# Slot budget of the shared SBUF slab tag and pacing of the SSD side work in the last z-projection loop of a fused hybrid SSD / chunk-MLP decoder step

A Trainium2 kernel in Tile, reviewed for correctness before it was run.

## The reference

~~~python
import jax, jax.numpy as jnp
from jax import lax
import numpy as np
D_MODEL = 2048
BATCH = 1
SEQ = 256
DEPTH = 1
DEC_BATCH = 8
DEC_SEQ = 4
PAST_LEN = 2048
PAGE_SIZE = 128
D_MIX = 2 * D_MODEL
D_SSD = D_MIX // 2
SSD_HEAD_DIM = 64
SSD_HEADS = D_SSD // SSD_HEAD_DIM
SSD_GROUPS = 4
SSD_STATE = 128
SSD_CHUNK = 128
CONV_W = 4
CONV_DIM = D_SSD + 2 * SSD_GROUPS * SSD_STATE
D_CM = D_MIX - D_SSD
CM_GROUPS = 16
CM_GROUP_DIM = D_CM // CM_GROUPS
CM_CHUNK = 128
D_FF = -(-(8 * D_MODEL) // (3 * 256)) * 256
D_PLE = 256
D_IN = 2 * D_SSD + 2 * SSD_GROUPS * SSD_STATE + SSD_HEADS + 2 * D_CM
EPS = 1e-6
kernel_name = "hybrid_ssd_chunkmlp_decoder_step"
def rmsnorm(x, g):
    xf = x.astype(jnp.float32)
    y = xf * lax.rsqrt(jnp.mean(xf * xf, axis=-1, keepdims=True) + EPS)
    return (y * g.astype(jnp.float32)).astype(x.dtype)
def causal_dwconv(xbc, buf, w, b):
    xp = jnp.concatenate([buf.astype(xbc.dtype), xbc], axis=1)
    y = lax.conv_general_dilated(
        xp, w[:, None, :].astype(xbc.dtype), window_strides=(1,), padding='VALID',
        dimension_numbers=('NWC', 'WIO', 'NWC'), feature_group_count=xbc.shape[-1])
    return y + b.astype(xbc.dtype), xp[:, -(CONV_W - 1):]
def ssd(x, dt, A, Bm, Cm, h0):
    b, L = x.shape[:2]
    Q = min(SSD_CHUNK, L)
    nc = L // Q
    G, Hg, P, N = SSD_GROUPS, SSD_HEADS // SSD_GROUPS, SSD_HEAD_DIM, SSD_STATE
    f32 = jnp.float32
    xr = x.astype(f32).reshape(b, nc, Q, G, Hg, P)
    dtr = dt.astype(f32).reshape(b, nc, Q, G, Hg)
    Br = Bm.astype(f32).reshape(b, nc, Q, G, N)
    Cr = Cm.astype(f32).reshape(b, nc, Q, G, N)
    acum = jnp.cumsum(dtr * A.astype(f32).reshape(G, Hg), axis=2)
    xdt = xr * dtr[..., None]
    mask = jnp.tril(jnp.ones((Q, Q), dtype=bool))[:, :, None, None]
    seg = acum[:, :, :, None] - acum[:, :, None, :]
    decay = jnp.exp(jnp.where(mask, seg, -jnp.inf))
    cb = jnp.einsum('bclgn,bcsgn->bclsg', Cr, Br)
    y_diag = jnp.einsum('bclsgh,bcsghp->bclghp', cb[..., None] * decay, xdt)
    decay_s = jnp.exp(acum[:, :, -1:] - acum)
    states = jnp.einsum('bcsgn,bcsgh,bcsghp->bcghpn', Br, decay_s, xdt)
    chunk_decay = jnp.exp(acum[:, :, -1])
    def step(h, inp):
        st, dc = inp
        return h * dc[..., None, None] + st, h
    hT, prev = lax.scan(step, h0.astype(f32).reshape(b, G, Hg, P, N),
                        (jnp.moveaxis(states, 1, 0), jnp.moveaxis(chunk_decay, 1, 0)))
    prev = jnp.moveaxis(prev, 0, 1)
    y_off = jnp.einsum('bclgn,bcghpn,bclgh->bclghp', Cr, prev, jnp.exp(acum))
    y = (y_diag + y_off).reshape(b, L, SSD_HEADS, P)
    return y, hT.reshape(b, SSD_HEADS, P, N)
def chunk_mlp(u, v, w_s, b_s):
    b, L = u.shape[:2]
    Q = min(CM_CHUNK, L)
    nc = L // Q
    w = w_s[:, :Q, :Q] * jnp.tril(jnp.ones((Q, Q), dtype=w_s.dtype))
    vr = v.reshape(b, nc, Q, CM_GROUPS, CM_GROUP_DIM)
    s = jnp.einsum('gts,bcsgd->bctgd', w, vr) + b_s[:, :Q].T[None, None, :, :, None]
    return u * s.reshape(b, L, D_CM)
def layer(h, p_l, ssm0, conv0, g_mix, w_in, conv_w, conv_b, dt_bias, a_log, d_skip,
          g_ssd, g_cm, w_s, b_s, w_out, g_ffn, w_gate, w_up, w_down, g_pg, w_pg, w_ple):
    b, L, _ = h.shape
    n = rmsnorm(h, g_mix)
    proj = n @ w_in
    i1 = D_SSD
    i2 = i1 + CONV_DIM
    i3 = i2 + SSD_HEADS
    i4 = i3 + D_CM
    z, xbc, dt_raw, u, v = (proj[..., :i1], proj[..., i1:i2], proj[..., i2:i3],
                            proj[..., i3:i4], proj[..., i4:])
    xbc_c, conv_new = causal_dwconv(xbc, conv0, conv_w, conv_b)
    xbc_c = jax.nn.silu(xbc_c)
    gn = SSD_GROUPS * SSD_STATE
    xs = xbc_c[..., :D_SSD].reshape(b, L, SSD_HEADS, SSD_HEAD_DIM)
    Bm = xbc_c[..., D_SSD:D_SSD + gn].reshape(b, L, SSD_GROUPS, SSD_STATE)
    Cm = xbc_c[..., D_SSD + gn:].reshape(b, L, SSD_GROUPS, SSD_STATE)
    dt = jax.nn.softplus(dt_raw.astype(jnp.float32) + dt_bias.astype(jnp.float32))
    A = -jnp.exp(a_log.astype(jnp.float32))
    y, ssm_new = ssd(xs, dt, A, Bm, Cm, ssm0)
    y = y + d_skip.astype(jnp.float32)[:, None] * xs.astype(jnp.float32)
    y = y.reshape(b, L, SSD_GROUPS, D_SSD // SSD_GROUPS) * \
        jax.nn.silu(z.astype(jnp.float32)).reshape(b, L, SSD_GROUPS, D_SSD // SSD_GROUPS)
    y_ssd = rmsnorm(y, g_ssd.reshape(SSD_GROUPS, -1)).reshape(b, L, D_SSD).astype(h.dtype)
    u = jax.nn.gelu(u)
    v = rmsnorm(jax.nn.gelu(v), g_cm)
    y_cm = chunk_mlp(u, v, w_s, b_s)
    h = h + jnp.concatenate([y_ssd, y_cm.astype(h.dtype)], axis=-1) @ w_out
    f = rmsnorm(h, g_ffn)
    h = h + (jax.nn.silu(f @ w_gate) * (f @ w_up)) @ w_down
    gate = jax.nn.sigmoid(rmsnorm(h, g_pg) @ w_pg)
    h = h + (p_l @ w_ple) * gate
    return h, ssm_new, conv_new, v
def setup_inputs(seed: int = 0) -> dict:
    key = jax.random.key(seed)
    ks = iter(jax.random.split(key, 32))
    nrm = lambda shape, s=1.0: s * jax.random.normal(next(ks), shape, jnp.float32)
    gain = lambda shape: 1.0 + 0.02 * jax.random.normal(next(ks), shape, jnp.float32)
    dt0 = jnp.exp(jax.random.uniform(next(ks), (DEPTH, SSD_HEADS), jnp.float32,
                                     np.log(1e-3), np.log(1e-1)))
    return {
        "x_prompt": nrm((BATCH, SEQ, D_MODEL)),
        "x_sample": nrm((DEC_BATCH, DEC_SEQ, D_MODEL)),
        "state_ssm": nrm((DEPTH, DEC_BATCH, SSD_HEADS, SSD_HEAD_DIM, SSD_STATE), 0.1),
        "state_conv": nrm((DEPTH, DEC_BATCH, CONV_W - 1, CONV_DIM)),
        "p_prompt": nrm((DEPTH, BATCH, SEQ, D_PLE)),
        "p_sample": nrm((DEPTH, DEC_BATCH, DEC_SEQ, D_PLE)),
        "g_mix": gain((DEPTH, D_MODEL)),
        "w_in": nrm((DEPTH, D_MODEL, D_IN), D_MODEL ** -0.5),
        "conv_w": nrm((DEPTH, CONV_W, CONV_DIM), CONV_W ** -0.5),
        "conv_b": nrm((DEPTH, CONV_DIM), 0.02),
        "dt_bias": dt0 + jnp.log(-jnp.expm1(-dt0)),
        "a_log": jnp.log(jax.random.uniform(next(ks), (DEPTH, SSD_HEADS), jnp.float32, 1.0, 16.0)),
        "d_skip": gain((DEPTH, SSD_HEADS)),
        "g_ssd": gain((DEPTH, D_SSD)),
        "g_cm": gain((DEPTH, D_CM)),
        "w_s": nrm((DEPTH, CM_GROUPS, CM_CHUNK, CM_CHUNK), 0.05),
        "b_s": 1.0 + nrm((DEPTH, CM_GROUPS, CM_CHUNK), 0.1),
        "w_out": nrm((DEPTH, D_MIX, D_MODEL), D_MIX ** -0.5),
        "g_ffn": gain((DEPTH, D_MODEL)),
        "w_gate": nrm((DEPTH, D_MODEL, D_FF), D_MODEL ** -0.5),
        "w_up": nrm((DEPTH, D_MODEL, D_FF), D_MODEL ** -0.5),
        "w_down": nrm((DEPTH, D_FF, D_MODEL), D_FF ** -0.5),
        "g_pg": gain((DEPTH, D_MODEL)),
        "w_pg": nrm((DEPTH, D_MODEL, D_MODEL), D_MODEL ** -0.5),
        "w_ple": nrm((DEPTH, D_PLE, D_MODEL), D_PLE ** -0.5),
        "g_final": gain((D_MODEL,)),
    }
def reference(x_prompt, x_sample, state_ssm, state_conv, p_prompt, p_sample, g_mix, w_in,
              conv_w, conv_b, dt_bias, a_log, d_skip, g_ssd, g_cm, w_s, b_s, w_out, g_ffn,
              w_gate, w_up, w_down, g_pg, w_pg, w_ple, g_final):
    bp = x_prompt.shape[0]
    ssm_zero = jnp.zeros((bp, SSD_HEADS, SSD_HEAD_DIM, SSD_STATE), x_prompt.dtype)
    conv_zero = jnp.zeros((bp, CONV_W - 1, CONV_DIM), x_prompt.dtype)
    hp, hs = x_prompt, x_sample
    ssm_p, conv_p, ssm_s, conv_s, v_s = [], [], [], [], []
    for i in range(DEPTH):
        lw = (g_mix[i], w_in[i], conv_w[i], conv_b[i], dt_bias[i], a_log[i], d_skip[i],
              g_ssd[i], g_cm[i], w_s[i], b_s[i], w_out[i], g_ffn[i], w_gate[i], w_up[i],
              w_down[i], g_pg[i], w_pg[i], w_ple[i])
        hp, sp, cp, _ = layer(hp, p_prompt[i], ssm_zero, conv_zero, *lw)
        hs, ss, cs, vs = layer(hs, p_sample[i], state_ssm[i], state_conv[i], *lw)
        ssm_p.append(sp); conv_p.append(cp)
        ssm_s.append(ss); conv_s.append(cs); v_s.append(vs)
    y_prompt = rmsnorm(hp, g_final)
    y_sample = rmsnorm(hs, g_final)
    return (y_prompt, y_sample, jnp.stack(ssm_p), jnp.stack(conv_p),
            jnp.stack(ssm_s), jnp.stack(conv_s), jnp.stack(v_s))
_first_inputs = setup_inputs
def setup_inputs(seed=0):
    import zlib
    import numpy as np
    out = dict(_first_inputs(seed))
    spreads = {}
    factors = {'d_skip': 22.5,
     'g_ssd': 4.914,
     'g_cm': 7.684,
     'g_ffn': 5.011,
     'g_pg': 64.0,
     'g_final': 7.416,
     'b_s': 3.288}
    for name, (base, spread) in spreads.items():
        noise = np.random.default_rng([zlib.crc32(name.encode()), seed]).standard_normal(out[name].shape)
        drawn = base * np.exp(spread * noise) if base else spread * noise
        out[name] = __import__('jax').numpy.asarray(drawn.astype(out[name].dtype))
    for name, factor in factors.items():
        out[name] = (out[name] * factor).astype(out[name].dtype)
    return out
_drawn_inputs = setup_inputs
def setup_inputs(seed=0):
    import zlib
    import numpy as np
    out = dict(_drawn_inputs(seed))
    spreads = {}
    factors = {'d_skip': 8.827, 'g_cm': 7.684, 'g_pg': 64.0, 'g_final': 7.451}
    for name, (base, spread) in spreads.items():
        noise = np.random.default_rng([zlib.crc32(name.encode()), seed]).standard_normal(out[name].shape)
        drawn = base * np.exp(spread * noise) if base else spread * noise
        out[name] = __import__('jax').numpy.asarray(drawn.astype(out[name].dtype))
    for name, factor in factors.items():
        out[name] = (out[name] * factor).astype(out[name].dtype)
    return out
~~~

## The kernel before

This version deadlocked:

~~~text
DeadlockException: Deadlock detected!
Tile lo_4941 (needed by I-4943, InstTensorScalarPtr from kernel.py::111) is waiting for a slot of tag 'slab' of pool 'slabs' (bufs=36); all of that tag's slots are held by cvo_3883, ge_4621, ge_4714, ge_4818, ge_4908, hi_2103, hi_2108, hi_2113, hi_2118, hi_3171, hi_3176, hi_3181, hi_3186, hi_4149, hi_4154, hi_4159, hi_4164, hi_4925, hi_4930, hi_4935, hi_4940, lo_2104, lo_2109, lo_2114, lo_2119, lo_3172, lo_3177, lo_3182, lo_3187, lo_4150, lo_4155, lo_4160, lo_4165, lo_4926, lo_4931, lo_4936.
Tile whi_5133 (needed by I-5135, InstTensorCopy from kernel.py::129) is waiting for a slot of tag 'whi' (without tag= or offset=, a tile's tag is its name) of pool 'stream' (bufs=3); all of that tag's slots are held by whi_4977, whi_5039, whi_5101.
Tile raw_5255 (needed by I-5256, InstDMACopy from kernel.py::121) is waiting for a slot of tag 'raw' (without tag= or offset=, a tile's tag is its name) of pool 'stream' (bufs=4); all of that tag's slots are held by raw_5131, raw_5161, raw_5193, raw_5223.
If the tiles on a line above must be live at the same time, raise bufs= for their tag or give some of them another tag.
  line 783, in kernel: with tile.TileContext(nc, schedule_with_timeline_sim=True) as tc:
~~~

~~~python
import math
from contextlib import ExitStack
import numpy as np
import concourse.bass as bass
import concourse.tile as tile
from concourse import mybir
from concourse._compat import with_exitstack
F32 = mybir.dt.float32
F32R = mybir.dt.float32r
I32 = mybir.dt.int32
AF = mybir.ActivationFunctionType
ALU = mybir.AluOpType
PSUM = bass.MemoryType.PSUM
P = 128
NT = 288
KD = 16
EPS = 1e-6
AHEAD = 120
SLOTS = dict(ah=16, al=16, slab=36, rs=1, sacc=2, ta=3, td=2)
GELU_A = math.sqrt(0.044715)
GELU_B = math.sqrt(2.0 / math.pi)
V_MIX, V_FFN, V_PG, V_FIN, V_SSD, V_CM, V_DSK, V_CB, V_CW = 0, 16, 32, 48, 64, 80, 96, 112, 136
NVEC = 232
C_T1, C_U, C_I, C_I4, C_RM, C_TS, C_US, C_BM = 0, 128, 256, 384, 416, 424, 552, 680
NCST = 936
NCV = 315
NCO = NCV - 3
@with_exitstack
def hybrid_step(ctx: ExitStack, tc: tile.TileContext, xT, wa, wd, wple, pT, vec, cst, wdt, dtal,
                sconv, h0T, wsT, wsS, bsP, bsS,
                o_y, o_ssmp, o_conv, o_ssms, o_v):
    nc = tc.nc
    cp = ctx.enter_context(tc.tile_pool(name="const", bufs=1))
    st = ctx.enter_context(tc.tile_pool(name="stream", bufs=3))
    sp = ctx.enter_context(tc.tile_pool(name="slabs", bufs=1))
    pa = ctx.enter_context(tc.tile_pool(name="pacc", bufs=3, space=PSUM))
    pb = ctx.enter_context(tc.tile_pool(name="pbig", bufs=5, space=PSUM))
    def slab(dt=F32, name="slab", tag="slab"):
        return sp.tile([P, NT], dt, tag=tag, name=name, bufs=SLOTS[tag])
    def big(name="pb"):
        return pb.tile([P, 512], F32, tag="pb", name=name)
    def small(shape, name, bufs=1, dt=F32):
        return cp.tile(shape, dt, tag=name, name=name, bufs=bufs)
    def r3(ap, b):
        return ap.rearrange("p (a b) -> p a b", b=b)
    def bc_in(ap, n):
        return ap.unsqueeze(2).to_broadcast([ap.shape[0], ap.shape[1], n])
    def bc_mid(ap, n):
        return ap.unsqueeze(1).to_broadcast([ap.shape[0], n, ap.shape[1]])
    def f32(ap):
        return ap.bitcast(F32)
    def rsqrt_compact(ss, n, eps, name, part=None):
        x = small([P, 3], name + "x")
        y = small([P, 3], name + "y")
        t = small([P, 3], name + "t")
        if part is None:
            nc.vector.tensor_scalar(x, ss, 1.0 / n, eps, op0=ALU.mult, op1=ALU.add)
        else:
            nc.vector.scalar_tensor_tensor(x, ss, 1.0 / n, part, op0=ALU.mult, op1=ALU.add)
        nc.vector.tensor_scalar(t.bitcast(I32), x.bitcast(I32), 1, None, op0=ALU.logical_shift_right)
        nc.vector.tensor_scalar(y.bitcast(I32), t.bitcast(I32), -1, 0x5F3759DF, op0=ALU.mult, op1=ALU.add)
        for _ in range(3):
            nc.vector.tensor_mul(t, y, y)
            nc.vector.scalar_tensor_tensor(t, t, -0.5, x, op0=ALU.mult, op1=ALU.mult)
            nc.vector.scalar_tensor_tensor(y, t, 1.5, y, op0=ALU.add, op1=ALU.mult)
        return y
    def rep4(pool, ap):
        r = pool.tile([P, P], F32, tag="rep4", name="rep4", bufs=5)
        nc.scalar.copy(r3(r, 32), bc_mid(ap, 4))
        return r
    def sum_tokens(ps, acc, first=True, last=True):
        for c, t in enumerate((0, P, NT - P)):
            nc.tensor.matmul(ps[:, c:c + 1], lhsT=acc[:, t:t + P], rhs=ones[:, 0:1], start=first, stop=last)
    def sum_compact(acc):
        ps = big()
        sum_tokens(ps, acc)
        return ps[:, 0:3]
    def rstd_compact(acc, n, eps, name, part=None):
        return rsqrt_compact(sum_compact(acc), n, eps, name, part)
    def bcast_tokens(r, keep_psum=False):
        ps = big()
        for c in range(2):
            nc.tensor.matmul(ps[:, c * P:(c + 1) * P], lhsT=r[:, c:c + 1].to_broadcast([P, P]),
                             rhs=ident, start=True, stop=True)
        nc.tensor.matmul(ps[:, 256:288], lhsT=r[:, 2:3].to_broadcast([P, P]),
                         rhs=ident[:, 96:128], start=True, stop=True)
        if keep_psum:
            return ps[:, :NT]
        o = slab(name="rs", tag="rs")
        nc.scalar.copy(o, ps[:, :NT])
        return o
    LONG = ("ah", "al")
    class SumSq:
        def __init__(self):
            self.acc = None
        def add(self, x, scratch=None):
            if self.acc is None:
                self.acc = slab(name="sacc", tag="sacc")
                nc.scalar.activation(self.acc, x, AF.Square)
                return
            s = scratch if scratch is not None else slab(name="sq", tag="ta")
            nc.scalar.activation(s, x, AF.Square)
            nc.vector.tensor_add(self.acc, self.acc, s)
    def split(x, gain=None, const=None, make=None, tags=("slab", "slab")):
        if make is None:
            hi, lo = slab(F32R, "hi", tags[0]), slab(F32R, "lo", tags[1])
        else:
            hi, lo = make(F32R, "hi"), make(F32R, "lo")
        if gain is not None:
            nc.scalar.activation(hi, x, AF.Identity, scale=gain)
            nc.vector.scalar_tensor_tensor(lo, x, gain, f32(hi), op0=ALU.mult, op1=ALU.subtract)
        elif const is not None:
            nc.scalar.activation(hi, x, AF.Copy, scale=const)
            nc.vector.scalar_tensor_tensor(lo, x, const, f32(hi), op0=ALU.mult, op1=ALU.subtract)
        else:
            nc.scalar.copy(hi, x)
            nc.vector.tensor_sub(lo, x, f32(hi))
        return hi, lo
    def load(src, k):
        raw = st.tile([P, 1024], F32, tag="raw", name="raw", bufs=4)
        nc.sync.dma_start(raw[:, :k * P], src.rearrange("p k m -> p (k m)"))
        return raw
    def split_w(raw, n):
        w_hi = st.tile([P, 1024], F32R, tag="whi", name="whi")
        w_lo = st.tile([P, 1024], F32R, tag="wlo", name="wlo")
        a, b = w_hi[:, :n * P], w_lo[:, :n * P]
        r = raw[:, :n * P]
        with tc.high_priority(offset=AHEAD):
            nc.scalar.copy(a, r)
            nc.vector.tensor_sub(b, r, f32(a))
        return w_hi, w_lo
    def mm3(ps, w, k, act, first, last):
        hi, lo = act
        wh, wl = w[0][:, k * P:(k + 1) * P], w[1][:, k * P:(k + 1) * P]
        nc.tensor.matmul(ps, lhsT=wh, rhs=hi, start=first, stop=False)
        nc.tensor.matmul(ps, lhsT=wh, rhs=lo, start=False, stop=False)
        nc.tensor.matmul(ps, lhsT=wl, rhs=hi, start=False, stop=last)
    def mtile(src, acts):
        ps = pa.tile([P, NT], F32, tag="acc", name="acc")
        total = len(acts)
        for k0 in range(0, total, 8):
            n = min(8, total - k0)
            w = split_w(load(src[:, k0:k0 + n], n), n)
            for i in range(n):
                mm3(ps, w, i, acts[k0 + i], k0 + i == 0, k0 + i == total - 1)
        return ps
    vecs = small([P, NVEC], "vec")
    csts = small([P, NCST], "cst")
    dtals = small([P, 64], "dtal")
    scv = small([P, 24, 8, 3], "scv")
    cvo = small([P, 24, 9, 3], "cvo")
    ones = small([P, P], "ones")
    T1, U, ident = (csts[:, c:c + P] for c in (C_T1, C_U, C_I))
    I4 = csts[:, C_I4:C_I4 + 32]
    rmask = csts[:, C_RM:C_RM + 8]
    TsR, UsR = csts[0:32, C_TS:C_TS + P], csts[0:32, C_US:C_US + P]
    Ts, Us = TsR[:, 0:32], UsR[:, 0:32]
    bmask = csts[:, C_BM:C_BM + 256]
    def vcol(base, i):
        return vecs[:, base + i:base + i + 1]
    warm = small([P, 1], "warm")
    nc.gpsimd.memset(ones, 1.0)
    nc.scalar.activation(warm, ones[:, 0:1], AF.Exp)
    start = tc.tile_pool(name="start", bufs=1)
    s0 = start.__enter__()
    xin = [s0.tile([P, 2, NT], F32, name=f"xin{q}") for q in range(8)]
    wdts = s0.tile([P, KD, 32], F32, name="wdts")
    gw = s0.tile([P, KD, 32], F32, name="gw")
    cwh = small([P, 120], "cwh")
    wu = big("warm")
    for _ in range(14):
        nc.tensor.matmul(wu[:, 0:P], lhsT=ones, rhs=ones, start=True, stop=True)
    for q in range(8):
        (nc.scalar if q % 2 else nc.sync).dma_start(xin[q], xT[:, 2 * q:2 * q + 2])
    nc.sync.dma_start(vecs, vec)
    nc.scalar.dma_start(csts, cst)
    first = {(m, 0): load(wa[m, :, 0:8], 8) for m in range(3)}
    nc.scalar.dma_start(wdts, wdt)
    nc.scalar.dma_start(dtals, dtal)
    nc.scalar.dma_start(scv, sconv)
    pss = big("pss")
    for q in range(8):
        sq = s0.tile([P, 2, NT], F32, tag="sq", name="sq", bufs=4)
        nc.scalar.activation(sq, xin[q], AF.Square)
        for j in range(2):
            sum_tokens(pss, sq[:, j], first=q + j == 0, last=q + j == 8)
    halves = {at: split_w(raw, 8) for at, raw in first.items()}
    nc.vector.tensor_mul(gw, wdts, bc_in(vecs[:, V_MIX:V_MIX + 16], 32))
    rs0 = bcast_tokens(rsqrt_compact(pss[:, 0:3], 2048.0, EPS, "rm"), keep_psum=True)
    n_act = []
    ps01 = [big("ps01")[:, 0:NT] for _ in range(2)] + [pa.tile([P, NT], F32, tag="acc", name="acc")]
    pdt = big("pdt")
    for q in range(8):
        nc.vector.tensor_mul(xin[q], xin[q], bc_mid(rs0, 2))
        for k in (2 * q, 2 * q + 1):
            xk = xin[q][:, k % 2]
            n_act.append(split(xk, gain=vcol(V_MIX, k), tags=LONG))
            for m in range(3):
                if (m, k // 8) not in halves:
                    halves[m, 1] = split_w(load(wa[m, :, 8:16], 8), 8)
                mm3(ps01[m], halves[m, k // 8], k % 8, n_act[k], k == 0, k == KD - 1)
            nc.tensor.matmul(pdt[32 * (k % 4):32 * (k % 4) + 32, 0:NT], lhsT=gw[:, k], rhs=xk,
                             start=k < 4, stop=k >= 12, tile_position=(0, 32 * (k % 4)))
    nc.vector.tensor_scalar_mul(cwh, vecs[:, V_CB:V_CB + 120], 0.5)
    dt = small([P, 3, 32], "dt")
    dtA = small([P, 3, 32], "dtA")
    dtAh = small([P, 3, 32], "dtAh", dt=F32R)
    dtAl = small([P, 3, 32], "dtAl", dt=F32R)
    Ur = small([P, P], "Ur", dt=F32R)
    dec = small([P, 3, 32], "dec")
    Etm = small([P, 2, 32], "Etm")
    dec1 = small([P, 32], "dec1")
    decS = small([P, 8, 32], "decS")
    def dt_work():
        df = s0.tile([P, 384], F32, name="dtf")
        nc.scalar.copy(df[:, 0:NT], pdt[:, 0:NT])
        nc.vector.tensor_copy(r3(df[:, NT:384], 32), bc_mid(df[:, 256:288], 3))
        pd = big("pd")
        for c in range(3):
            nc.tensor.matmul(pd[:, 32 * c:32 * c + 32], lhsT=df[:, c * P:(c + 1) * P], rhs=I4, start=True, stop=True)
        x, t, w, s = (small([P, 3, 32], "dtw" + n) for n in "xtws")
        for c in range(3):
            nc.vector.tensor_add(x[:, c], pd[:, 32 * c:32 * c + 32], dtals[:, 0:32])
        nc.vector.scalar_tensor_tensor(t, x, -1.0, x, op0=ALU.mult, op1=ALU.max)
        nc.scalar.activation(t, t, AF.Exp, scale=-1.0)
        nc.vector.tensor_scalar_add(w, t, 2.0)
        nc.vector.reciprocal(w, w)
        nc.vector.tensor_mul(w, w, t)
        nc.vector.tensor_mul(s, w, w)
        nc.vector.tensor_scalar_mul(t, s, 1.0 / 17.0)
        for j in (15, 13, 11, 9, 7, 5, 3):
            nc.vector.scalar_tensor_tensor(t, t, 1.0 / j, s, op0=ALU.add, op1=ALU.mult)
        nc.vector.scalar_tensor_tensor(t, t, 1.0, w, op0=ALU.add, op1=ALU.mult)
        nc.vector.tensor_scalar_max(x, x, 0.0)
        nc.vector.scalar_tensor_tensor(dt, t, 2.0, x, op0=ALU.mult, op1=ALU.add)
        ea = small([P, 32], "ea")
        nc.scalar.activation(ea, dtals[:, 32:64], AF.Exp)
        nc.vector.scalar_tensor_tensor(dtA, dt, -1.0, bc_mid(ea, 3), op0=ALU.mult, op1=ALU.mult)
        nc.vector.tensor_copy(dtAh, dtA)
        nc.vector.tensor_sub(dtAl, dtA, f32(dtAh))
        nc.scalar.copy(Ur, U)
    def decay_work():
        ps = big("pdec")
        nc.tensor.matmul(ps[:, 0:64], lhsT=U, rhs=dtA[:, 0:2], start=True, stop=True)
        nc.tensor.matmul(ps[:, 64:96], lhsT=UsR, rhs=dtA[0:32, 2], start=True, stop=True)
        nc.tensor.matmul(ps[:, 96:128], lhsT=T1, rhs=dtA[:, 1], start=True, stop=True)
        nc.tensor.matmul(ps[:, 128:160], lhsT=TsR, rhs=dtA[0:32, 2], start=True, stop=True)
        nc.tensor.matmul(ps[:, 160:192], lhsT=ones, rhs=dtA[:, 1], start=True, stop=True)
        nc.scalar.activation(dec.rearrange("p a b -> p (a b)"), ps[:, 0:96], AF.Exp)
        nc.scalar.activation(Etm.rearrange("p a b -> p (a b)"), ps[:, 96:160], AF.Exp)
        nc.scalar.activation(dec1, ps[:, 160:192], AF.Exp)
    def decay_sample():
        ps = big("pdec")
        for b in range(8):
            nc.tensor.matmul(ps[:, 192 + 32 * b:224 + 32 * b], lhsT=rmask[0:32, b:b + 1].to_broadcast([32, P]),
                             rhs=dtA[0:32, 2], start=True, stop=True)
        nc.scalar.activation(decS.rearrange("p a b -> p (a b)"), ps[:, 192:448], AF.Exp)
    sd_box = {}
    ssd_done = set()
    conv = {}
    def samples(ap):
        return ap[:, 259:NCV].rearrange("p (b t) -> p b t", t=7)[:, :, 0:4]
    def conv_tile(i, ps):
        sd = sd_box["pool"]
        cb, a, t = (sd.tile([P, NCV], F32, tag=n, name=n, bufs=b) for n, b in (("cbuf", 3), ("cva", 2), ("cvt", 2)))
        nc.gpsimd.memset(cb[:, 0:3], 0.0)
        nc.scalar.copy(cb[:, 259:NCV].rearrange("p (b t) -> p b t", t=7)[:, :, 0:3], scv[:, i])
        new = cb[:, 259:NCV].rearrange("p (b t) -> p b t", t=7)[:, :, 3:7]
        nc.scalar.copy(cb[:, 3:259], ps[:, 0:256])
        nc.scalar.copy(new, r3(ps[:, 256:288], 4))
        ao, to = a[:, 0:NCO], t[:, 0:NCO]
        o = slab(name="cvo")
        wt = [cwh[:, 24 + 4 * i + j:25 + 4 * i + j] for j in range(4)]
        nc.scalar.activation(ao, cb[:, 0:NCO], AF.Identity, scale=wt[0], bias=cwh[:, i:i + 1])
        for j in range(1, 4):
            nc.vector.scalar_tensor_tensor(ao, cb[:, j:j + NCO], wt[j], ao, op0=ALU.mult, op1=ALU.add)
        nc.scalar.activation(to, ao, AF.Tanh)
        nc.vector.scalar_tensor_tensor(o[:, 0:256], t[:, 0:256], 1.0, a[:, 0:256], op0=ALU.add, op1=ALU.mult)
        nc.vector.scalar_tensor_tensor(r3(o[:, 256:288], 4), samples(t), 1.0, samples(a), op0=ALU.add, op1=ALU.mult)
        nc.scalar.copy(cvo[:, i, 0], cb[:, 256:259])
        nc.scalar.copy(cvo[:, i, 1:9], new[:, :, 1:4])
        conv[i] = o
    def ssd_group(g):
        sd = sd_box["pool"]
        def T(shape, name, bufs=1, dtp=F32):
            return sd.tile(shape, dtp, tag=name, name=name, bufs=bufs)
        xs = [conv[4 * g + j] for j in range(4)]
        Bf, Cf = conv.pop(16 + g), conv.pop(20 + g)
        hs = slice(8 * g, 8 * g + 8)
        def cols(ap, c):
            return ap[:, c * P:(c + 1) * P]
        def make_R(c, hb):
            rh, rl = T([P, 512], "Rh", 1, F32R), T([P, 512], "Rl", 1, F32R)
            k = 8 * g + 4 * hb
            for r, d in ((rh, dtAh), (rl, dtAl)):
                for i in range(4):
                    nc.scalar.activation(cols(r, i), T1, AF.Identity, scale=f32(d[:, c, k + i:k + i + 1]))
            return rh, rl
        def seg(R):
            ps = big()
            nc.tensor.matmul(ps, lhsT=Ur, rhs=R[0], start=True, stop=False)
            nc.tensor.matmul(ps, lhsT=Ur, rhs=R[1], start=False, stop=True)
            M = T([P, 512], "M", 4)
            nc.scalar.activation(M, ps, AF.Exp)
            return M
        def mask(M, c):
            nc.vector.tensor_mul(r3(M, P), r3(M, P), bc_mid(cbm[:, c], 4))
        def x_tm(src, c):
            ps = big()
            for j in range(4):
                nc.tensor.transpose(cols(ps, j), src[j], ident)
            xd = T([P, 512], "xdt", 3)
            nc.vector.tensor_mul(r3(xd, 64), r3(ps, 64), bc_in(dt[:, c, hs], 64))
            xw = T([P, 512], "xw", 2)
            for h in range(8):
                nc.scalar.activation(xw[:, 64 * h:64 * h + 64], xd[:, 64 * h:64 * h + 64], AF.Identity,
                                     scale=dec[:, c, 8 * g + h:8 * g + h + 1])
            return xd, xw
        def y_chunk(c, xd, M, yoE):
            py = big()
            for j in range(4):
                for e in range(2):
                    h = 2 * j + e
                    nc.tensor.matmul(py[64 * e:64 * e + 64, j * P:(j + 1) * P], lhsT=xd[:, h * 64:h * 64 + 64],
                                     rhs=cols(M[h // 4], h % 4), start=True, stop=yoE is None)
                if yoE is not None:
                    nc.tensor.matmul(cols(py, j), lhsT=cols(yoE, j), rhs=ident, start=False, stop=True)
            for j in range(4):
                o = cols(xs[j], c)
                nc.vector.scalar_tensor_tensor(o, o, vcol(V_DSK, 4 * g + j), cols(py, j), op0=ALU.mult, op1=ALU.add)
        def scaled(ps, e):
            o = T([P, 512], "yoE", 1)
            nc.vector.tensor_mul(r3(o, 64), r3(ps, 64), bc_in(Etm[:, e, hs], 64))
            return o
        def new_states(q):
            for i in range(2):
                b = 2 * q + i
                bm = T([P, P], "bm", 2, F32R)
                nc.scalar.activation(bm, f32(bst), AF.Identity, scale=rmask[:, b:b + 1])
                ps = big()
                nc.tensor.matmul(ps, lhsT=bm, rhs=xst, start=True, stop=True)
                nc.vector.tensor_add(h0[q][:, i], h0[q][:, i], ps)
            nc.gpsimd.dma_start(o_ssms[g, q // 2, :, 2 * (q % 2):2 * (q % 2) + 2], h0[q])
        def decay_h0(q):
            for i in range(2):
                hh = h0[q][:, i]
                nc.vector.tensor_mul(r3(hh, 64), r3(hh, 64), bc_in(decS[:, 2 * q + i, hs], 64))
        h0 = []
        for q in range(4):
            t = T([P, 2, 512], "h0", 4)
            nc.gpsimd.dma_start(t, h0T[g, q // 2, :, 2 * (q % 2):2 * (q % 2) + 2])
            h0.append(t)
        brep = rep4(sd, Bf[:, 256:288])
        R0 = [make_R(0, hb) for hb in range(2)]
        xrep = [rep4(sd, xs[j][:, 256:288]) for j in range(4)]
        yield
        ps = big()
        for c in range(2):
            nc.tensor.matmul(cols(ps, c), lhsT=cols(Bf, c), rhs=cols(Cf, c), start=True, stop=True)
        nc.tensor.matmul(ps[0:32, 256:288], lhsT=Bf[:, 256:288], rhs=Cf[:, 256:288], start=True, stop=True)
        cbm = T([P, 2, P], "cbm")
        cbs = T([32, 32], "cbs")
        nc.vector.tensor_mul(cbm, r3(ps[:, 0:256], P), bc_mid(T1, 2))
        nc.vector.tensor_mul(cbs, ps[0:32, 256:288], Ts)
        M0 = [seg(r) for r in R0]
        ps = big()
        for c in range(2):
            nc.tensor.transpose(cols(ps, c), cols(Bf, c), ident)
        nc.tensor.transpose(cols(ps, 2), brep, ident)
        btm = T([P, 256], "btm")
        nc.scalar.copy(btm, ps[:, 0:256])
        bst = T([P, P], "bst", dtp=F32R)
        nc.scalar.copy(bst, ps[:, 256:384])
        for q in (32, 96):
            nc.vector.tensor_sub(bst[q:q + 32], ps[q:q + 32, 256:384], f32(bst[q:q + 32]))
        xd0, xw0 = x_tm([cols(x, 0) for x in xs], 0)
        R1 = [make_R(1, hb) for hb in range(2)]
        for m in M0:
            mask(m, 0)
        yield
        M1 = [seg(r) for r in R1]
        xd1, xw1 = x_tm([cols(x, 1) for x in xs], 1)
        ps = big()
        nc.tensor.matmul(ps, lhsT=cols(btm, 0), rhs=xw0, start=True, stop=True)
        S = T([P, 512], "S")
        nc.scalar.copy(S, ps)
        for m in M1:
            mask(m, 1)
        Rs = T([32, 8, 32], "Rs")
        nc.vector.tensor_mul(Rs, bc_mid(Ts, 8), bc_in(dtA[0:32, 2, hs], 32))
        yield
        y_chunk(0, xd0, M0, None)
        ps = big()
        nc.tensor.matmul(ps, lhsT=cols(Cf, 1), rhs=S, start=True, stop=True)
        yoE = scaled(ps, 0)
        nc.vector.tensor_mul(r3(S, 64), r3(S, 64), bc_in(dec1[:, hs], 64))
        ps = big()
        nc.tensor.matmul(ps, lhsT=cols(btm, 1), rhs=xw1, start=True, stop=True)
        nc.vector.tensor_add(S, S, ps)
        nc.gpsimd.dma_start(o_ssmp[:, 512 * g:512 * g + 512], S)
        ps = big()
        nc.tensor.matmul(ps[0:32, 0:256], lhsT=Us, rhs=Rs.rearrange("p a b -> p (a b)"), start=True, stop=True)
        Msm = T([32, 8, 32], "Msm")
        nc.scalar.activation(Msm.rearrange("p a b -> p (a b)"), ps[0:32, 0:256], AF.Exp)
        xdr, xwr = x_tm(xrep, 2)
        Cb = T([P, 8, 32], "Cb")
        nc.vector.tensor_mul(Cb, bc_mid(Cf[:, 256:288], 8), bmask.rearrange("p (a b) -> p a b", b=32))
        nc.vector.tensor_mul(Msm, Msm, bc_mid(cbs, 8))
        yield
        y_chunk(1, xd1, M1, yoE)
        po = big()
        for b in (0, 2, 4, 6, 1, 3, 5, 7):
            q = 32 * (b // 2)
            nc.tensor.matmul(po[q:q + 32, :], lhsT=Cb[:, b], rhs=h0[b // 2][:, b % 2], start=b % 2 == 0,
                             stop=b % 2 == 1, tile_position=(0, q))
        yoS = scaled(po, 1)
        xst = T([P, 512], "xst", dtp=F32R)
        nc.scalar.copy(xst, xwr)
        nc.vector.tensor_sub(xst[64:128], xwr[64:128], f32(xst[64:128]))
        for q in range(4):
            decay_h0(q)
        yield
        py = big()
        for j in range(4):
            for e in range(2):
                h = 2 * j + e
                nc.tensor.matmul(py[64 * e:64 * e + 64, j * 32:j * 32 + 32], lhsT=xdr[0:32, h * 64:h * 64 + 64],
                                 rhs=Msm[:, h], start=True, stop=False, tile_position=(0, 64 * e))
            nc.tensor.matmul(py[:, j * 32:j * 32 + 32], lhsT=cols(yoS, j), rhs=I4, start=False, stop=True)
        for j in range(4):
            o = xs[j][:, 256:288]
            nc.vector.scalar_tensor_tensor(o, o, vcol(V_DSK, 4 * g + j), py[:, j * 32:j * 32 + 32],
                                           op0=ALU.mult, op1=ALU.add)
        ssd_done.add(g)
        for q in range(4):
            new_states(q)
            if q % 2:
                yield
    ycat = [None] * 32
    def z_tile(ps):
        zr, t = slab(name="zr"), slab(name="zt", tag="ta")
        nc.scalar.activation(t, ps, AF.Tanh, scale=0.5)
        nc.vector.scalar_tensor_tensor(zr, t, 1.0, ps, op0=ALU.add, op1=ALU.mult)
        return zr
    def y_gate(i, zr, grp):
        y = conv[i]
        nc.vector.tensor_mul(y, y, zr)
        grp.add(y, scratch=zr)
    def y_norm_a(g, grp):
        return g, rstd_compact(grp.acc, 512.0, 4.0 * EPS, "rg")
    def y_norm_b(g, r):
        rb = bcast_tokens(r)
        for j in range(4):
            i = 4 * g + j
            y = conv.pop(i)
            nc.vector.tensor_mul(y, y, rb)
            ycat[i] = split(y, gain=vcol(V_SSD, i))
    def gelu2(ps, v):
        t = slab(name="gt", tag="ta")
        nc.scalar.activation(t, ps, AF.Square, scale=GELU_A)
        nc.vector.scalar_tensor_tensor(t, t, 1.0, ps, op0=ALU.add, op1=ALU.mult)
        nc.scalar.activation(t, t, AF.Tanh, scale=GELU_B)
        nc.vector.scalar_tensor_tensor(v, t, 1.0, ps, op0=ALU.add, op1=ALU.mult)
        return v, t
    vS_box = [None]
    sS_box = [None]
    vv = {}
    ss = {}
    def v_tile(i, ps, nv):
        v, t = gelu2(ps, slab(name="ge"))
        nv.add(v, scratch=t)
        nc.scalar.activation(vS_box[0][:, i], v[:, 256:288], AF.Identity, scale=vcol(V_CM, i))
        nc.scalar.activation(v[:, 0:256], v[:, 0:256], AF.Identity, scale=vcol(V_CM, i))
        vv[i] = v
    def spatial_weights(mp):
        bss = mp.tile([P, KD, 4], F32, name="bss")
        wss = mp.tile([P, KD, 4, 4], F32, name="wss")
        w = mp.tile([P, KD, P], F32, name="wsr")
        b = mp.tile([P, KD, P], F32, name="bsr")
        nc.gpsimd.dma_start(bss, bsS)
        nc.gpsimd.dma_start(wss, wsS)
        nc.gpsimd.dma_start(w, wsT)
        nc.gpsimd.dma_start(b.rearrange("p a b -> p (a b)"), bsP[0:1].partition_broadcast(P))
        nc.vector.tensor_mul(w, w, bc_mid(T1, KD))
        return bss, wss, w, b
    def spatial(nv, mp, bss, wss, w, b):
        vS = vS_box[0]
        sS = sS_box[0] = mp.tile([P, KD, 32], F32, name="sS")
        r = rstd_compact(nv.acc, 2048.0, 4.0 * EPS, "rv")
        vts = {}
        def to_tokens(g):
            v = vv.pop(g)
            ps = big()
            for c in range(2):
                nc.tensor.transpose(ps[:, c * P:(c + 1) * P], v[:, c * P:(c + 1) * P], ident)
            vts[g] = slab(name="vt")
            nc.vector.tensor_mul(r3(vts[g][:, 0:256], P), r3(ps[:, 0:256], P), bc_in(r[:, 0:2], P))
        def mix(g):
            vt = vts.pop(g)
            ps = big()
            for c in range(2):
                nc.tensor.matmul(ps[:, c * P:(c + 1) * P], lhsT=vt[:, c * P:(c + 1) * P], rhs=w[:, g],
                                 start=True, stop=True)
            ss[g] = slab(name="s")
            nc.vector.tensor_add(r3(ss[g][:, 0:256], P), r3(ps[:, 0:256], P), bc_mid(b[:, g], 2))
        yield
        for g in range(2):
            to_tokens(g)
        rb = bcast_tokens(r)
        nc.vector.tensor_mul(vS, vS, bc_mid(rb[:, 256:288], KD))
        nc.gpsimd.dma_start(o_v, vS)
        v4 = vS.rearrange("p g (b t) -> p g b t", t=4)
        s4 = sS.rearrange("p g (b t) -> p g b t", t=4)
        tm = mp.tile([P, KD, 8], F32, name="tm")
        for t in range(4):
            o = s4[:, :, :, t]
            for s_ in range(t + 1):
                nc.vector.tensor_mul(tm, v4[:, :, :, s_], bc_in(wss[:, :, t, s_], 8))
                nc.vector.tensor_add(o, tm, o if s_ else bc_in(bss[:, :, t], 8))
        yield
        for g in range(2, KD, 2):
            mix(g - 2)
            to_tokens(g)
            mix(g - 1)
            to_tokens(g + 1)
            yield
        mix(KD - 2)
        mix(KD - 1)
    def u_tile(i, u):
        s = ss.pop(i)
        nc.vector.tensor_mul(u[:, 0:256], u[:, 0:256], s[:, 0:256])
        nc.vector.tensor_mul(u[:, 256:288], u[:, 256:288], sS_box[0][:, i])
        ycat[16 + i] = split(u, const=0.5)
    side = []
    def advance(n=1):
        for _ in range(n):
            while side:
                try:
                    next(side[0])
                    break
                except StopIteration:
                    side.pop(0)
    hp_box, mid_box = {}, []
    def mlp_pools():
        sd_pool.__exit__(None, None, None)
        hp = ctx.enter_context(tc.tile_pool(name="hp", bufs=1))
        h = hp.tile([P, KD, NT], F32, name="h")
        mlp = tc.tile_pool(name="mlp", bufs=1)
        mp = mlp.__enter__()
        for q in range(4):
            nc.gpsimd.dma_start(h[:, 4 * q:4 * q + 4], xT[:, 4 * q:4 * q + 4])
        return hp, h, mlp, mp, spatial_weights(mp)
    def gate_group(g, zs):
        grp = SumSq()
        for j in range(4):
            y_gate(4 * g + j, zs[j], grp)
        yield
        mid = y_norm_a(g, grp)
        yield
        y_norm_b(*mid)
    at = 0
    for g in range(4):
        tiles = [16 + g, 20 + g] + list(range(4 * g, 4 * g + 4))
        zs = []
        for j, i in enumerate(tiles):
            ps = ps01[at] if at < 3 else mtile(wa[at], n_act)
            if at == 0:
                dt_work()
                start.__exit__(None, None, None)
                sd_pool = tc.tile_pool(name="ssd", bufs=1)
                sd_box["pool"] = sd_pool.__enter__()
                decay_work()
                decay_sample()
            at += 1
            conv_tile(i, ps)
            advance(1)
            if g and j in (1, 2, 4, 5):
                zs.append(z_tile(mtile(wa[24 + 4 * (g - 1) + len(zs)], n_act)))
                advance(1)
        if g:
            side.append(gate_group(g - 1, zs))
        side.append(ssd_group(g))
    nc.gpsimd.dma_start(o_conv, cvo)
    zs = []
    for j in range(4):
        zs.append(z_tile(mtile(wa[36 + j], n_act)))
        advance(2)
    nv = SumSq()
    vS_box[0] = small([P, KD, 32], "vS")
    side.append(gate_group(3, zs))
    nvt = 0
    while side or nvt < 2:
        v_tile(nvt, mtile(wa[56 + nvt], n_act), nv)
        nvt += 1
        advance(1)
        if 3 in ssd_done and not hp_box and not any(x.__name__ == "ssd_group" for x in side):
            hp_box["pools"] = mlp_pools()
    hp, h, mlp_pool, mp, sw = hp_box["pools"]
    for m in range(KD):
        ps = mtile(wa[40 + m], ycat[:16])
        nc.vector.tensor_add(h[:, m], h[:, m], ps)
    for i in range(nvt, KD):
        ps = mtile(wa[56 + i], n_act)
        v_tile(i, ps, nv)
    side.append(spatial(nv, mp, *sw))
    us = []
    for i in range(KD):
        ps = mtile(wa[72 + i], n_act)
        us.append(gelu2(ps, hp.tile([P, NT], F32, tag="u", name="u", bufs=4))[0])
        advance(1)
        while us and ss and i - len(us) + 1 in ss:
            k = i - len(us) + 1
            u_tile(k, us.pop(0))
    advance(100)
    for k in range(KD - len(us), KD):
        u_tile(k, us.pop(0))
    mlp_pool.__exit__(None, None, None)
    fp = ctx.enter_context(tc.tile_pool(name="ffn", bufs=8))
    def extra(dt, name):
        return fp.tile([P, NT], dt, tag="extra", name=name)
    nf = SumSq()
    f_act = []
    for m in range(KD):
        ps = mtile(wa[88 + m], ycat[16:])
        nc.vector.tensor_add(h[:, m], h[:, m], ps)
        f_act.append(split(h[:, m], gain=vcol(V_FFN, m), tags=LONG))
        nf.add(h[:, m])
    ple = []
    def embedding():
        def keep(dt, name):
            return hp.tile([P, NT], dt, tag="u", name=name, bufs=4)
        p_act = []
        for k in range(2):
            pin = hp.tile([P, NT], F32, tag="g2", name="pin", bufs=3)
            nc.gpsimd.dma_start(pin, pT[:, k])
            p_act.append(split(pin, make=keep))
        for q in range(2):
            for c in range(2):
                raw = st.tile([P, 1024], F32, tag="raw", name="raw", bufs=4)
                nc.sync.dma_start(raw, wple[q, :, 1024 * c:1024 * c + 1024])
                w = split_w(raw, 8)
                for j in range(4):
                    ps = big()[:, 0:NT]
                    for k in range(2):
                        mm3(ps, w, 2 * j + k, p_act[k], k == 0, k == 1)
                    o = fp.tile([P, NT], F32, tag="ple", name="ple", bufs=16)
                    nc.scalar.copy(o, ps)
                    ple.append(o)
    ng = SumSq()
    g_act = []
    rs = None
    for half in range(2):
        hid = []
        for m in range(22):
            mm = 22 * half + m
            pg = mtile(wa[104 + 2 * mm], f_act)
            pu = None
            if rs is None:
                r = rstd_compact(nf.acc, 2048.0, EPS, "rf")
                pu = mtile(wa[105 + 2 * mm], f_act)
                rs = bcast_tokens(r)
            G = hp.tile([P, NT], F32, tag="g2", name="G", bufs=3)
            t, u = slab(name="Gt", tag="ta"), slab(name="Up", tag="td")
            nc.vector.tensor_mul(G, pg, rs)
            nc.scalar.activation(t, G, AF.Tanh, scale=0.5)
            nc.vector.scalar_tensor_tensor(G, t, 1.0, G, op0=ALU.add, op1=ALU.mult)
            if pu is None:
                pu = mtile(wa[105 + 2 * mm], f_act)
            nc.vector.scalar_tensor_tensor(u, pu, 0.5, rs, op0=ALU.mult, op1=ALU.mult)
            nc.vector.tensor_mul(u, u, G)
            hid.append(split(u, make=extra if m >= 18 else None))
        for m in range(KD):
            ps = mtile(wd[half, m], hid)
            nc.vector.tensor_add(h[:, m], h[:, m], ps)
            if half == 1:
                g_act.append(split(h[:, m], gain=vcol(V_PG, m), tags=LONG))
                ng.add(h[:, m])
                if m == 9:
                    embedding()
    no = SumSq()
    wait, rs = [], None
    for m in range(KD):
        wait.append(mtile(wa[192 + m], g_act))
        if m == 0:
            r = rstd_compact(ng.acc, 2048.0, EPS, "rp")
            continue
        if rs is None:
            rs = bcast_tokens(r)
        for k in range(m + 1 - len(wait), m + 1):
            ps = wait.pop(0)
            G = hp.tile([P, NT], F32, tag="g2", name="G", bufs=3)
            nc.vector.tensor_mul(G, ps, rs)
            nc.scalar.activation(G, G, AF.Tanh, scale=0.5)
            nc.vector.scalar_tensor_tensor(G, G, 1.0, ple[k], op0=ALU.add, op1=ALU.mult)
            nc.vector.scalar_tensor_tensor(h[:, k], G, 0.5, h[:, k], op0=ALU.mult, op1=ALU.add)
            if k < KD - 1:
                no.add(h[:, k], scratch=G)
                if k == KD - 2:
                    part = small([P, 3], "part")
                    nc.vector.tensor_scalar(part, sum_compact(no.acc), 1.0 / 2048.0, EPS, op0=ALU.mult, op1=ALU.add)
            else:
                nc.scalar.activation(G, h[:, k], AF.Square)
            nc.scalar.activation(h[:, k], h[:, k], AF.Identity, scale=vcol(V_FIN, k))
    r = rstd_compact(G, 2048.0, EPS, "ro", part)
    rs = bcast_tokens(r, keep_psum=True)
    rp = slab(name="rsb", tag="rs")
    nc.scalar.copy(rp, rs)
    for q in range(8):
        hq = h[:, 2 * q:2 * q + 2]
        if q % 3 == 2:
            nc.gpsimd.tensor_mul(hq, hq, bc_mid(rp, 2))
        else:
            nc.vector.tensor_mul(hq, hq, bc_mid(rs, 2))
        (nc.sync if q % 2 else nc.scalar).dma_start(o_y[:, 2 * q:2 * q + 2], hq)
def _consts():
    c = np.zeros((P, NCST), np.float32)
    i = np.arange(P)
    c[:, C_T1:C_T1 + P] = i[:, None] <= i[None, :]
    c[:, C_U:C_U + P] = i[:, None] > i[None, :]
    c[:, C_I:C_I + P] = i[:, None] == i[None, :]
    tok = i % 32
    c[:, C_I4:C_I4 + 32] = tok[:, None] == np.arange(32)[None, :]
    c[:, C_RM:C_RM + 8] = (tok // 4)[:, None] == np.arange(8)[None, :]
    a = np.arange(32)
    same = (a[:, None] // 4) == (tok[None, :] // 4)
    c[0:32, C_TS:C_TS + P] = same & (a[:, None] <= tok[None, :])
    c[0:32, C_US:C_US + P] = same & (a[:, None] > tok[None, :])
    c[:, C_BM:C_BM + 256] = ((a[None, :] // 4) == np.arange(8)[:, None]).reshape(1, 256)
    return c
def _tiles(w):
    k, m = w.shape
    return w.reshape(k // P, P, m // P, P).transpose(2, 1, 0, 3)
def _cols(v):
    return v.reshape(-1, P).T
def _layout(a):
    f = {k: np.asarray(v) for k, v in a.items()}
    x = np.concatenate([f["x_prompt"].reshape(256, 2048), f["x_sample"].reshape(32, 2048)])
    p = np.concatenate([f["p_prompt"].reshape(256, 256), f["p_sample"].reshape(32, 256)])
    w_in = f["w_in"][0]
    wi = _tiles(np.concatenate([w_in[:, :5120], w_in[:, 5152:]], axis=1))
    z, xbc, u, v = wi[0:16], wi[16:40], wi[40:56], wi[56:72]
    wo = f["w_out"][0]
    gu = np.stack([_tiles(f["w_gate"][0]), _tiles(f["w_up"][0])], axis=1).reshape(88, P, 16, P)
    xbc = xbc[[t for g in range(4) for t in [16 + g, 20 + g] + list(range(4 * g, 4 * g + 4))]]
    wa = np.concatenate([xbc, z, _tiles(wo[:2048]), v, u, _tiles(wo[2048:]), gu,
                         _tiles(f["w_pg"][0])])
    dn = f["w_down"][0]
    wd = np.stack([_tiles(dn[:2816]), _tiles(dn[2816:])])
    wple = _tiles(f["w_ple"][0]).reshape(2, 8, P, 2, P).transpose(0, 2, 1, 3, 4).reshape(2, P, 2048)
    cw = f["conv_w"][0].reshape(4, 24, P).transpose(2, 1, 0).reshape(P, 96)
    vec = np.concatenate([_cols(f["g_mix"][0]), _cols(f["g_ffn"][0]), _cols(f["g_pg"][0]), _cols(f["g_final"]),
                          _cols(f["g_ssd"][0]), _cols(f["g_cm"][0]), _cols(np.repeat(f["d_skip"][0], 64)),
                          _cols(f["conv_b"][0]), cw], axis=1)
    dtal = np.broadcast_to(np.concatenate([f["dt_bias"][0], f["a_log"][0]]), (P, 64))
    h0 = f["state_ssm"][0].transpose(3, 0, 1, 2).reshape(P, 2, 4, 4, 512).transpose(3, 1, 0, 2, 4)
    ws = f["w_s"][0]
    bs = f["b_s"][0]
    out = dict(
        xT=x.T.reshape(16, P, NT).transpose(1, 0, 2), wa=wa, wd=wd, wple=wple,
        pT=p.T.reshape(2, P, NT).transpose(1, 0, 2), vec=vec, cst=_consts(),
        wdt=w_in[:, 5120:5152].reshape(16, P, 32).transpose(1, 0, 2), dtal=dtal,
        sconv=f["state_conv"][0].reshape(8, 3, 24, P).transpose(3, 2, 0, 1), h0T=h0,
        wsT=ws.transpose(2, 0, 1), wsS=np.broadcast_to(ws[:, :4, :4], (P, 16, 4, 4)),
        bsP=bs.reshape(1, 2048), bsS=np.broadcast_to(bs[:, :4], (P, 16, 4)),
    )
    return {k: np.ascontiguousarray(v) for k, v in out.items()}
_INS = ["xT", "wa", "wd", "wple", "pT", "vec", "cst", "wdt", "dtal", "sconv", "h0T", "wsT", "wsS", "bsP", "bsS"]
_OUTS = [((P, 16, NT), "float32"), ((P, 2048), "float32"), ((P, 24, 9, 3), "float32"),
         ((4, 2, P, 4, 512), "float32"), ((P, 16, 32), "float32")]
def kernel(**inputs):
    import concourse.bacc as _bacc
    from concourse.bass_utils import run_bass_kernel_spmd as _run
    lay = _layout(inputs)
    nc = _bacc.Bacc("TRN2", target_bir_lowering=False, num_devices=1)
    arrays, args = {}, []
    for name in _INS:
        a = lay[name]
        arrays[f"in_{name}_dram"] = a
        args.append(nc.dram_tensor(f"in_{name}_dram", a.shape, mybir.dt.from_np(a.dtype), kind="ExternalInput").ap())
    for i, (shape, dtype) in enumerate(_OUTS):
        dt = mybir.dt.from_np(np.dtype(dtype))
        args.append(nc.dram_tensor(f"out_{i}_dram", shape, dt, kind="ExternalOutput").ap())
    with tile.TileContext(nc, schedule_with_timeline_sim=True) as tc:
        hybrid_step(tc, *args)
    r = _run(nc, [arrays], core_ids=[0])
    y, ssmp, cv, ssms, v = (np.asarray(r.results[0][f"out_{i}_dram"]) for i in range(len(_OUTS)))
    y = y.transpose(2, 1, 0).reshape(NT, 2048)
    ssm_p = ssmp.reshape(P, 32, 64).transpose(1, 2, 0)[None, None]
    cv = cv.transpose(2, 3, 1, 0).reshape(9, 3, 3072)
    ssm_s = ssms.transpose(1, 3, 0, 4, 2).reshape(8, 4, 8, 64, P).reshape(8, 32, 64, P)[None]
    vs = v.transpose(2, 1, 0).reshape(8, 4, 2048)[None]
    return tuple(np.ascontiguousarray(t) for t in (
        y[:256].reshape(1, 256, 2048), y[256:].reshape(8, 4, 2048), ssm_p, cv[0:1][None], ssm_s, cv[1:][None], vs))
~~~

## The change

The change removes a build-time deadlock over the `slab` tag. It gives that tag two more slots, and it advances the interleaved SSD and gating work three steps per z tile instead of two. The last SSD group then finishes inside the z loop, so fewer v tiles are alive when the final gated norm writes its hi/lo operands. The spare slots leave the scheduler some slack.

~~~diff
--- before.py
+++ after.py
@@ -15,9 +15,9 @@
 NT = 288
 KD = 16
 EPS = 1e-6
 AHEAD = 120
-SLOTS = dict(ah=16, al=16, slab=36, rs=1, sacc=2, ta=3, td=2)
+SLOTS = dict(ah=16, al=16, slab=38, rs=1, sacc=2, ta=3, td=2)
 GELU_A = math.sqrt(0.044715)
 GELU_B = math.sqrt(2.0 / math.pi)
 V_MIX, V_FFN, V_PG, V_FIN, V_SSD, V_CM, V_DSK, V_CB, V_CW = 0, 16, 32, 48, 64, 80, 96, 112, 136
 NVEC = 232
@@ -583,9 +583,9 @@
     nc.gpsimd.dma_start(o_conv, cvo)
     zs = []
     for j in range(4):
         zs.append(z_tile(mtile(wa[36 + j], n_act)))
-        advance(2)
+        advance(3)
     nv = SumSq()
     vS_box[0] = small([P, KD, 32], "vS")
     side.append(gate_group(3, zs))
     nvt = 0
~~~

## The check

The check is the build for the chip, then a run in the instruction-level simulator with its race detector on. The run must end, and the outputs must be finite and agree with the reference within bounds. The ways it can end:

A. it passes
B. a data race: two accesses to the same memory (SBUF, PSUM or DRAM) that nothing orders, a PSUM bank conflict among them
C. a semaphore race: a wait that different increments can meet, or an increment or clear that is not ordered with a wait and can change what the wait sees
D. deadlock or hang: instructions wait on each other for ever, whether the build finds the cycle, the simulator stops, or the run times out
E. NaN or inf turns up in an output or on the way
F. wrong values: finite, but they differ from the reference by more than the check allows
G. a read of memory that was never written or still holds another tile's data, or an access out of bounds
H. the build refuses the kernel: no space, an operand or instruction that the hardware rules do not allow, or a check of the builder such as low-precision accumulation
I. the chip stops the program with an error

## The review, before the run

**Slab liveness, old and new.** `ssd_group` yields seven times and `gate_group` twice.
- Before the z loop, `side` is [gate2, ssd3] in both versions.
- With `advance(2)`, eight steps leave ssd3 at its sixth yield. The `while side or nvt < 2` loop then makes four v tiles. The last split in `y_norm_b` needs 32 `ycat` halves, one `cvo` and four `ge`: 37 against 36. That is the reported dump.
- With `advance(3)`, twelve steps are available. Gate2 takes three, the third also giving ssd3's first yield. Step 9 is the seventh yield and step 10 exhausts ssd3.
- Only gate3 is then left, so the loop makes three v tiles. The peak is 32 + 1 + 3 = 36, which fits in 38.

**Other slab peaks.**
- The z loop peaks near 32.
- The `u_tile` phase ends at 32.
- `hid` uses 18 × 2 = 36, with the last four tiles in `extra`.
- None exceeds 38, so the slab deadlock is closed.

**Other tags under the new pacing.**
- `sacc` holds `nv` and gate3: two of two.
- `rs` has one live tile at a time.
- `xdt`, `xw`, `M` and `h0` are used by one SSD group at a time, because `advance` only steps `side[0]`.
- `mlp_pools()` now runs after the first v tile. By then `3 in ssd_done` holds and no `ssd_group` remains, so closing `sd_pool` is legal.
- Tile orders reuse of the freed space.

**SBUF space: the place that deserves least trust.** The two slots cost 2 × 1152 = 2304 bytes per partition for the whole kernel, since `slabs` stays open throughout. The tightest moment is while `ssd` is open. With each slot rounded up to 32 bytes per partition:
- `const`: 19,008. This includes the eighteen 12-byte rsqrt tiles, `part`, `warm` and `vS`.
- `stream`: 4 × 4096 + 3 × 4096 + 3 × 4096 = 40,960.
- `slabs`: 16 + 16 + 38 + 1 + 2 + 3 + 2 = 78 slots, 89,856.
- `ssd`: 63,360. This is conv buffers 8,960; `rep4` 2,560; `Rh`/`Rl` 4,096; `M` 8,192; `xdt` 6,144; `xw` 4,096; `yoE` 2,048; `bm` 1,024; `h0` 16,384; and 9,856 for `cbm`, `cbs`, `btm`, `bst`, `S`, `Rs`, `Msm`, `Cb` and `xst`.

The total is 213,184 bytes. The Trainium skill's page "SBUF — State Buffer" gives about 208 KiB usable on trn2 after the descriptor scratch, which is 212,992. The overrun is about 192 bytes.

With 36 slots the total was 210,880, so the earlier build had room and reached the scheduler's deadlock. About 2.1 KB was free, enough for one more slab but not two. Without rounding, the sum is about 212,636 and would just fit. The margin is thin, but rounding small tiles up is the allocator's habit.

**Later pools.** `hp` + `mlp` (46,720) and `hp` + `ffn` (54,144) are below `ssd`. `start` is 33,280. All are safe.

**PSUM.** `pacc` 3 + `pbig` 5 is eight banks.
- In `y_chunk` and the sample `py`, each column block finishes before the next `start`. `po` and `pdt` keep their open groups in separate quadrants.
- `pss` is doubtful. `sum_tokens(pss, ...)` opens three column groups in one bank and accumulates over 16 blocks. Under the zero-region rule in the Trainium skill's "PSUM — Partial Sum Buffer", the second and third `start` clear the first columns' written bits. Block 0 would then be lost for prompt tokens, a scale error near 3%. The change does not touch this code.

**Races and semaphores.** Tile generates every wait, and the change adds no manual synchronisation.

**Numerics.** Nothing in the arithmetic changed. The tanh-form activations and the bit-trick rsqrt are finite for these ranges.

Chances: A 30%, B 1%, C 1%, D 7%, E 1%, F 8%, G 1%, H 50%, I 1%.

Forecast: H

## The result

The version was refused by the build.

~~~text
ValueError: Not enough space for pool "ssd" with 61.875 kb per partition, max_allocated=0 in MemoryType.SB. There was 61.53125 kb per partition left
  Pool allocated at kernel.py:571
  line 784, in kernel: hybrid_step(tc, *args)
~~~

## The repair

A later version passed the same check. Against the failing version:

~~~diff
--- before.py
+++ after.py
@@ -65,12 +65,13 @@
             nc.vector.scalar_tensor_tensor(y, t, 1.5, y, op0=ALU.add, op1=ALU.mult)
         return y
     def rep4(pool, ap):
-        r = pool.tile([P, P], F32, tag="rep4", name="rep4", bufs=5)
+        r = pool.tile([P, P], F32, tag="rep4", name="rep4", bufs=4)
         nc.scalar.copy(r3(r, 32), bc_mid(ap, 4))
         return r
     def sum_tokens(ps, acc, first=True, last=True):
         for c, t in enumerate((0, P, NT - P)):
-            nc.tensor.matmul(ps[:, c:c + 1], lhsT=acc[:, t:t + P], rhs=ones[:, 0:1], start=first, stop=last)
+            nc.tensor.matmul(ps[:, c:c + 1], lhsT=acc[:, t:t + P], rhs=ones[:, 0:1], start=first and c == 0,
+                             stop=last and c == 2)
     def sum_compact(acc):
         ps = big()
         sum_tokens(ps, acc)
@@ -352,7 +353,6 @@
             h0.append(t)
         brep = rep4(sd, Bf[:, 256:288])
         R0 = [make_R(0, hb) for hb in range(2)]
-        xrep = [rep4(sd, xs[j][:, 256:288]) for j in range(4)]
         yield
         ps = big()
         for c in range(2):
@@ -378,6 +378,7 @@
         for m in M0:
             mask(m, 0)
         yield
+        xrep = [rep4(sd, xs[j][:, 256:288]) for j in range(4)]
         M1 = [seg(r) for r in R1]
         xd1, xw1 = x_tm([cols(x, 1) for x in xs], 1)
         ps = big()
~~~

## Which parts matter

Each of these was run through the same check:

- only the part of the repair at lines 73 to 73 (from `nc.tensor.matmul(ps[:, c:c + 1], lhsT=acc[:, t:t + P], rhs=ones[:, 0:1`) of the failing version: was refused by the build, as before
- only the part of the repair at lines 381 to 381 (from `M1 = [seg(r) for r in R1]`) of the failing version: was refused by the build, as before
- the repair without its part at lines 68 to 68 (from `r = pool.tile([P, P], F32, tag="rep4", name="rep4", bufs=5)`) of the failing version: was refused by the build, as before
- the repair without its part at lines 355 to 355 (from `xrep = [rep4(sd, xs[j][:, 256:288]) for j in range(4)]`) of the failing version: passed the check

## Why

**The fault.** `SLOTS = dict(ah=16, al=16, slab=38, rs=1, sacc=2, ta=3, td=2)` adds two slots to the `slab` tag. A slab is `[P, NT]` in a 4-byte dtype, so 288 × 4 = 1152 bytes per partition. The change therefore costs 2304 bytes. The `slabs` pool is entered on `ctx`, so it stays open for the whole kernel.

The `ssd` pool opens while `const`, `stream` and `slabs` are all held. Its size is the sum over its tags of slot size times `bufs`. It asks for 61.875 kb, which is 63,360 bytes. The tool reports 61.53125 kb left, which is 63,008 bytes. The pool is 352 bytes short, so the build refuses it.

With 36 slots the space left would have been 63,008 + 2304 = 65,312 bytes, or 1952 to spare. This agrees with the earlier version, which was stopped by a slot deadlock and not by a lack of space. One more slab would have left 800 bytes to spare. The second is the one that does not fit.

By the code, `advance(3)` has no part in the refusal. It changes when the side work is issued and adds no tag and no slot.

**What removes it.** The line that matters is `r = pool.tile([P, P], F32, tag="rep4", name="rep4", bufs=5)`, lowered to `bufs=4`. One `rep4` slot is 128 × 4 = 512 bytes. The pool shrinks to 62,848 bytes and fits with 160 to spare. The runs agree: the repair without this line was refused as before. This is a cure, since the pool really needs less memory. `slab=38` and `advance(3)` stay in the version that passed.

**The move of `xrep`.** With five slots, `brep` and the four `xrep` tiles could all be live at once. The move writes `xrep` after the code that transposes `brep`, so four slots serve. Adding the later line alone was refused. Leaving the early line in place as well still passed, so its deletion is not needed. In that run the early tiles are never read, because `xrep` is bound again before `x_tm(xrep, 2)`. That run therefore does not show whether the old order alone works with four slots. By the code the fifth copy would wait for the transpose of `brep`, which does not depend on that copy, so no cycle is visible (not run).

**The change in `sum_tokens`.** It has nothing to do with the refusal: alone, it was refused as before. It addresses a separate matter. For `pss`, three column groups in one bank each began with `start`, then accumulated over 16 blocks. By the zero-region rule that the review cites, each later `start` clears the written bits of the earlier columns. The second block then overwrites columns 0 and 1. With `start=first and c == 0` the bank is cleared once. For `sum_compact`, which has one block, both forms give the same sums.

**Not settled.** The repair without the `sum_tokens` part was not run, so nothing shows whether the old form would have failed the check. The `bufs=4` edit alone was not run, nor was `slab=36` or `slab=37` with `advance(3)`. By the figures above both would fit in space, and the review's count of 36 live slabs suggests that they might also schedule.

## On a chip

The build refuses the kernel, so it never reaches a chip, but the limit is real. The Trainium skill's "SBUF — State Buffer" gives 224 KiB per partition less 16 KiB for the DMA-descriptor scratch, and memory taken beyond that could only come from the scratch or from addresses with no memory behind them. DMAs issued from GpSimd use that scratch, and this kernel issues such DMAs. No run shows such a placement.

## The review in hindsight

The review was right in both cause and letter. The deciding step was to add up every pool open at the same time as `ssd`, instead of stopping once the slab deadlock was closed. Its figure for `ssd`, 63,360 bytes, equals the tool's 61.875 kb exactly, which also shows that slots are rounded up within that pool and agrees with its step of 32 bytes.

One number was off. It wrote "The overrun is about 192 bytes", while the tool's figures give 352. The missing 160 bytes lie in the other pools, in something else that was allocated, or in the budget it took from 208 KiB; the output does not say which. The same 160 bytes make its "About 2.1 KB was free" a little high, since 1952 bytes were free. Its conclusion that one more slab fits and two do not still holds.

Its doubt about `pss` named the function that the repair later changed. Every run that got past the build had that change, so the doubt is neither confirmed nor refuted.

## What to carry to other kernels

When a deadlock is answered by raising a slot count, multiply the new slots by their bytes per partition and add up every pool open at the tightest moment, small tiles rounded up. A pool that stays open for the whole kernel takes its extra slots from every later pool, so the refusal can name a pool that the change never touched. Before adding slots, look for a tag whose tiles need not all be live at once; moving a write later in the code can free a slot. A build refusal also hides whatever lies behind it, so where several accumulation groups are open at once in one PSUM bank and one 32-partition quadrant, still check that they use disjoint columns and that only the first matmul issued there carries `start`.
